# A change to a kernel

A Trainium2 kernel in raw Bass. Each change is traced through the code before it is run; then its result is given, and at the end why.

## The inputs

From the reference program:

~~~python
D_MODEL = 1024
BATCH = 1
SEQ = 256
DEPTH = 1
GRID_W = 64
CTX_LEN = 256
S5_WIDTH = 512
S5_GROUP = 16
S5_GROUPS = S5_WIDTH // S5_GROUP
S5_STATE = 64
SGU_WIDTH = 512
SGU_GROUPS = 8
SGU_GROUP_DIM = SGU_WIDTH // SGU_GROUPS
CHUNK = 128
FFN_HIDDEN = 2816
CONV_K = 3
N_BRANCH = 2
IN_WIDTH = S5_WIDTH + 2 * SGU_WIDTH + N_BRANCH * D_MODEL
N_MOD = 6
EPS = 1e-6
DT_MIN = 1e-3
DT_MAX = 1e-1
kernel_name = 'hybrid_s5_sgu_convffn_block'
~~~

The reference program's inputs, by name, type and shape:

~~~text
x: float32 [1, 256, 1024]
c: float32 [1, 1024]
ctx: float32 [1, 256, 1024]
c_ctx: float32 [1024]
w_ada: float32 [1, 1024, 6144]
b_ada: float32 [1, 6144]
g_mix: float32 [1, 1024]
w_in: float32 [1, 1024, 3584]
s5_a_re: float32 [1, 2, 32, 64]
s5_a_im: float32 [1, 2, 32, 64]
s5_log_step: float32 [1, 2, 32]
s5_b_re: float32 [1, 2, 32, 64, 16]
s5_b_im: float32 [1, 2, 32, 64, 16]
s5_c_re: float32 [1, 2, 32, 16, 64]
s5_c_im: float32 [1, 2, 32, 16, 64]
s5_d: float32 [1, 512]
s5_w_glu: float32 [1, 512, 512]
s5_b_glu: float32 [1, 512]
sgu_ln_g: float32 [1, 512]
sgu_ln_b: float32 [1, 512]
sgu_w: float32 [1, 8, 128, 128]
sgu_b: float32 [1, 8, 128]
w_proj_a: float32 [1, 512, 1024]
w_proj_b: float32 [1, 512, 1024]
b_gate: float32 [1, 2048]
w_out: float32 [1, 1024, 1024]
g_ffn: float32 [1, 1024]
w_up: float32 [1, 1024, 5632]
conv_w: float32 [1, 3, 3, 5632]
conv_b: float32 [1, 5632]
w_down: float32 [1, 2816, 1024]
g_final: float32 [1024]
~~~

## The kernel

This version passes the check below. Parts that the changes do not touch are left out, as marked.

~~~python
from contextlib import ExitStack
import numpy as np
import concourse.bass as bass
from concourse import mybir
F32 = mybir.dt.float32
ALU = mybir.AluOpType
ACT = mybir.ActivationFunctionType
P = 128
D = 1024
KD = D // P
TOK = 256
GRID_W = 64
GRID_H = TOK // GRID_W
S5W = 512
KS = S5W // P
G, H, N = 32, 16, 64
PAIRS = G // 2
CT = 32
NCT = P // CT
T = 8
CH = TOK // T
LAGS = 2 * T - 1
FFN = 2816
KF = FFN // P
NMOD = 6
EPS = 1e-6
TWO_PI = 2.0 * np.pi
ROUND_MAGIC = 12582912.0
RING = 4
UNIT = 2048
U_INU, U_ADA1, U_V, U_ZU, U_LOOP = 0, 2, 4, 6, 8
LOOPS = 4
PART1, PART2 = 2, 1
U_GLU = U_LOOP + 4 * LOOPS
U_PROJ = U_GLU + 1
U_OUT = U_PROJ + 8
UNITS = U_OUT + 8
BLK = 8
USLOTS = 11
UP_ROUNDS = KF // USLOTS
_PK = {}
_at = 0
for _name, _w in [("c", KD), ("c_ctx", KD), ("b_ada", NMOD * KD), ("g_mix", KD), ("g_ffn", KD), ("g_final", KD),
                  ("b_gate", 2 * KD), ("b_glu", KS), ("s5_d", KS), ("conv_b", 2 * KF), ("pick", 2), ("conv_w", 2 * KF * 9)]:
    _PK[_name] = (_at, _at + _w)
    _at += _w
PKW = _at
DP = 2 * PAIRS
S5RAW = DP * 2 + DP * H * 4
def build(nc, x_t, ctx_t, pk, s5raw, log_step, early_w, ring_w, up_w, ln, sgu_w, sgu_b, out):
    with ExitStack() as ctx:
        def sb(name, n):
            return ctx.enter_context(nc.sbuf_tensor(name, [P, n], F32))
        def sem(name):
            return ctx.enter_context(nc.semaphore(name))
        bank = [ctx.enter_context(nc.psum_tensor(f"bank{i}", [P, 512], F32)) for i in range(8)]
        s5_region = sb("s5_region", 8192 + 9216 + 4096 + 4096)
        w_in_s5 = s5_region[:, 0:8192].rearrange("p (d r q m) -> p d r q m", d=2, r=2, q=PAIRS)
# ... lines 59 to 61 left out
        m_region = s5_region[:, 17408:17408 + 4096]
# ... lines 63 to 65 left out
        e_region = s5_region[:, 21504:21504 + 4096]
# ... lines 67 to 70 left out
        up_ring = s5_region[:, 0:USLOTS * UNIT].rearrange("p (s n) -> p s n", s=USLOTS)
        x_region = sb("x_region", KD * TOK)
        x_sb = x_region[:, :].rearrange("p (k t) -> p k t", k=KD)
        carry = x_region[:, :].rearrange("p (c s) -> p c s", c=2 * DP)
        ctx_region = sb("ctx_region", KD * TOK)
        ctx_sb = ctx_region[:, :].rearrange("p (k t) -> p k t", k=KD)
        u_chunk = ctx_region[:, :].rearrange("p (g c) -> p g c", g=G)
# ... lines 78 to 91 left out
        ring = ring_region[:, :].rearrange("p (s n) -> p s n", s=RING)
        ffn_act = ring_region[:, 0:KF * TOK].rearrange("p (j t) -> p j t", j=KF)
# ... lines 94 to 101 left out
        squares = z_region[:, 1024:2048].rearrange("p (b n) -> p b n", b=2)
        y_b = z_u
        wide_same, wide_cross = z_region[:, 1024:1536], z_region[:, 1536:2048]
        y_a = z_region[:, 1024:2048].rearrange("p (m t) -> p m t", m=KS)
        entering = merge_tmp.rearrange("p b t -> p (b t)")[:, 0:(BLK - 1) * 2 * DP].rearrange("p (b c) -> p b c", c=2 * DP)
        sgu_b_sb = sb("sgu_b_sb", 512)[:, :].rearrange("p (j q) -> p j q", j=4)
        rstd = sb("rstd", 512)
        pk_sb = sb("pk_sb", PKW)
# ... lines 110 to 125 left out
        def par(name):
            a, b = _PK[name]
            return pk_sb[:, a:b]
        early = [gate_region[:, k * UNIT:(k + 1) * UNIT] for k in range(2)] + \
                [s5_region[:, k * UNIT:(k + 1) * UNIT] for k in range(4)] + [ring[:, 2, :], ring[:, 3, :]]
        u_dram = nc.dram_tensor("u_scratch", [KS, P, T, 2 * CH], F32)
        k_dram = nc.dram_tensor("k_scratch", [KS, P, LAGS * H], F32)
        s_pk, s_raw, s_x, s_ctx = sem("pk_loaded"), sem("s5_raw_loaded"), sem("x_loaded"), sem("ctx_loaded")
        s_ls = sem("log_step_loaded")
        s_ring = [sem(f"ring_loaded{i}") for i in range(RING)]
        s_unit = sem("unit_multiplied")
        s_up = [sem(f"up_loaded{i}") for i in range(USLOTS)]
        s_up_used = sem("up_used")
        s_const, s_pad = sem("constants_set"), sem("pad_zeroed")
        s_sq, s_sq_used = sem("squares_ready"), sem("squares_used")
        s_stat, s_std, s_rstd = sem("stat_summed"), sem("std_ready"), sem("rstd_ready")
        s_csilu = sem("c_silu_ready")
        s_early = [sem(f"early_unit_loaded{k}") for k in range(6)]
        s_cpad = sem("c_pad_zeroed")
        s_sqx = sem("squares_of_x_ready")
        s_rows, s_pick = sem("modulation_rows_ready"), sem("modulation_in_psum")
        s_ada_ps, s_mod1, s_scale1 = sem("ada_in_psum"), sem("mod1_ready"), sem("scale1_ready")
        s_norm, s_h = sem("normed_ready"), sem("h_ready")
# ... lines 149 to 152 left out
        s_u_ps, s_uf, s_u_out, s_uchunk = sem("u_in_psum"), sem("u_feat_ready"), sem("u_stored"), sem("u_chunk_loaded")
# ... lines 154 to 158 left out
        s_e_ps, s_e, s_scan = sem("e_in_psum"), sem("e_evacuated"), sem("scan_step")
        s_gate = sem("gate_ready")
        s_mod2, s_scale2 = sem("mod2_ready"), sem("scale2_ready")
        s_y8_ps, s_y8, s_y_tr = sem("y_by_chunk_in_psum"), sem("y_by_chunk_ready"), sem("y_transposed")
        s_y, s_ygelu = sem("y_with_skip_ready"), sem("y_gelu_ready")
        s_glu_ps, s_glu, s_ya = sem("glu_in_psum"), sem("glu_gate_ready"), sem("y_a_ready")
        s_pr_ps, s_mg = sem("proj_in_psum"), sem("merged_ready")
        s_xr = sem("x_reloaded")
        s_x1 = sem("x1_ready")
        s_norm2, s_h2 = sem("normed2_ready"), sem("h2_ready")
        s_up_ps, s_upsb, s_conv = sem("up_in_psum"), sem("up_evacuated"), sem("conv_tap")
        s_silu, s_act = sem("silu_ready"), sem("ffn_act_ready")
        s_dn_ps, s_x2, s_fin, s_stored = sem("down_in_psum"), sem("x2_ready"), sem("final_ready"), sem("out_stored")
# ... lines 172 to 174 left out
        PROJ_BANK = (4, 5, 7, 0)
        OUT_BANK = (1, 2, 4, 5)
        CONV_OPS = 18
        block = ctx.enter_context(nc.Block())
        def ring_ready(pe, u):
            pe.wait_ge(s_ring[u % RING], 16 * (u // RING + 1))
        @block.sync
        def _(sp):
            sp.dma_start(x_region[:, :], x_t).then_inc(s_x, 16)
            sp.dma_start(ctx_region[:, :], ctx_t).then_inc(s_ctx, 16)
            for u in range(2):
                sp.dma_start(ring[:, u, :], ring_w[u]).then_inc(s_ring[u], 16)
            for k in range(6):
                sp.dma_start(early[k], early_w[k]).then_inc(s_early[k], 16)
            for u in range(2, RING):
                sp.dma_start(ring[:, u, :], ring_w[u]).then_inc(s_ring[u], 16)
            sp.wait_ge(s_unit, RING)
            for u in range(RING, 2 * RING):
                sp.dma_start(ring[:, u % RING, :], ring_w[u]).then_inc(s_ring[u % RING], 16)
            full = UNITS // RING
            with sp.Fori(2, full) as i:
                for s in range(RING):
                    sp.wait_ge(s_unit, i * RING + (s - RING + 1))
                    sp.dma_start(ring[:, s, :], ring_w[bass.ds(i * RING + s, 1)].rearrange("a p n -> p (a n)")).then_inc(s_ring[s], 16)
            for u in range(full * RING, UNITS):
                sp.wait_ge(s_unit, u - RING + 1)
                sp.dma_start(ring[:, u % RING, :], ring_w[u]).then_inc(s_ring[u % RING], 16)
            sp.wait_ge(s_y8_ps, 2)
            for s in range(USLOTS):
                sp.dma_start(up_ring[:, s, :], up_w[s]).then_inc(s_up[s], 16)
            with sp.Fori(1, UP_ROUNDS + 1) as r:
                for s in range(USLOTS):
                    sp.wait_ge(s_up_used, r * USLOTS + (s - USLOTS + 1))
                    sp.dma_start(up_ring[:, s, :], up_w[bass.ds(r * USLOTS + s, 1)].rearrange("a p n -> p (a n)")).then_inc(s_up[s], 16)
            for m in range(KD):
                sp.wait_ge(s_fin, m + 1)
                sp.dma_start(out[:, m, :], x_sb[:, m, :]).then_inc(s_stored, 16)
            sp.wait_ge(s_stored, 16 * KD)
        @block.gpsimd
        def _(pool):
            pool.memset(ones[:, :], 1.0).then_inc(s_const, 1)
            pool.memset(c_pad, 0.0).then_inc(s_cpad, 1)
            pool.memset(ident[:, :], 0.0).then_inc(s_pool, 1)
            pool.wait_ge(s_pool, 1)
            pool.affine_select(out=ident[:, :], in_=ident[:, :], compare_op=ALU.not_equal, fill=1.0, base=0,
                               pattern=[[-1, P]], channel_multiplier=1).then_inc(s_const, 1)
            pool.memset(b_pad, 0.0).then_inc(s_pad, 1)
            pool.dma_start(sgu_b_sb[0:64, :, :], sgu_b[0:1].partition_broadcast(64)).then_inc(s_ln, 16)
            pool.dma_start(sgu_b_sb[64:128, :, :], sgu_b[1:2].partition_broadcast(64)).then_inc(s_ln, 16)
            pool.wait_ge(s_unit, U_V)
            pool.dma_start(ln_sb, ln.partition_broadcast(P)).then_inc(s_ln, 16)
            pool.dma_start(sgu_w_sb, sgu_w).then_inc(s_ln, 16)
            pool.wait_ge(s_y8_ps, 2)
            pool.dma_start(x_region[:, :], x_t).then_inc(s_xr, 16)
            pool.sem_inc(s_act, 2)
            with pool.Fori(0, KF // 2) as i:
                for b in range(2):
                    pool.wait_ge(s_silu, i * 2 + (b + 1))
                    pool.tensor_tensor(ffn_act[:, bass.ds(i * 2 + b, 1), :].rearrange("p a t -> p (a t)"), silu_sb[:, b, :],
                                       conv[:, b, TOK:2 * TOK], ALU.mult).then_inc(s_act, 1)
        @block.tensor
        def _(pe):
            pe.wait_ge(s_const, 1)
            for k in range(KD):
                pe.wait_ge(s_sq, k + 1)
                pe.wait_ge(s_sqx, k + 1)
                pe.matmul(bank[7][:, :], ones[:, :], squares[:, k % 2, :], start=(k == 0),
                          stop=(k == KD - 1)).then_inc(s_sq_used, 1)
            pe.wait_ge(s_csilu, 1)
            def modulation_rows(dst, unit, count):
                u3 = unit.rearrange("p (a k n) -> p k a n", a=2, k=KD)
                for k in range(KD):
                    c = k % NCT
                    mx = pe.matmul(dst[c * CT:(c + 1) * CT, :].rearrange("p (a n) -> p a n", a=2), c_pad[:, k, :], u3[:, k],
                                   start=(k < NCT), stop=(k >= KD - NCT), skip_group_check=True)
                mx.then_inc(count, 1)
            def first_rows(k):
                if k < 6:
                    pe.wait_ge(s_early[k], 16)
                else:
                    ring_ready(pe, U_ADA1 + k - 6)
                if k == 3:
                    pe.wait_ge(s_std, 1)
                elif k >= 4:
                    pe.wait_ge(s_mod1, k - 3)
                modulation_rows(bank[4 + k % 4][:, 0:2 * P], early[k], s_ada_ps)
            def first_pick(k):
                pe.wait_ge(s_rows, k + 1)
                for a in range(2):
                    mx = pe.matmul(bank[4 + k % 4][:, 2 * P + 2 * a:2 * P + 2 * a + 2], rows1[:, k % 2, a * P:(a + 1) * P], par("pick"),
                                   start=True, stop=True)
                mx.then_inc(s_pick, 1)
            def u_of_tile(k):
                pe.wait_ge(s_h, 2 * (k + 1))
                for m in range(KS):
                    if k == 0 and m % 2 == 0:
                        ring_ready(pe, U_INU + m // 2)
                    mx = pe.matmul(bank[m][:, :], ring[:, U_INU + m // 2, ((m % 2) * KD + k) * P:((m % 2) * KD + k + 1) * P],
                                   h_all[:, k, :], start=(k == 0), stop=(k == KD - 1))
                    if k == KD - 1:
                        mx.then_inc(s_unit, 1)
# ... lines 276 to 311 left out
            for i in range(2):
                u = U_ZU + i
                ring_ready(pe, u)
                for mm in range(2):
                    for k in range(KD):
                        mx = pe.matmul(bank[4 + i][:, mm * TOK:(mm + 1) * TOK], ring[:, u % RING, (mm * KD + k) * P:(mm * KD + k + 1) * P],
                                       h_x[:, k, :], start=(k == 0), stop=(k == KD - 1))
                mx.then_inc(s_unit, 1)
            pe.wait_ge(s_bpad, 1)
            pe.wait_ge(s_ca, 2)
            pe.wait_ge(s_v, 2)
            for q in range(PAIRS):
# ... lines 324 to 330 left out
                                       start=(d == 1 and r == 0), stop=(d == 0 and r == 1), skip_group_check=True)
                if q % 8 == 7:
                    mx.then_inc(s_k_ps, 1)
            pe.wait_ge(s_uchunk, 16 * T)
            for job in range(8):
                d, r, q0 = job // 4, (job // 2) % 2, 8 * (job % 2)
                if job < 4:
                    pe.wait_ge(s_uf, KS)
                else:
                    pe.wait_ge(s_e, job - 3)
                for q in range(q0, q0 + 8):
                    for g2 in range(2):
                        rhs = u_chunk[:, 2 * q + g2, :].rearrange("p (a c) -> p a c", a=2)
                        if d == 1:
                            rhs = rhs[:, :, ::-1]
                        mx = pe.matmul(bank[job % 4][g2 * N:(g2 + 1) * N, (q - q0) * 2 * CH:(q - q0 + 1) * 2 * CH],
                                       w_in_s5[:, d, r, q, g2 * N:(g2 + 1) * N], rhs, start=True, stop=True)
                mx.then_inc(s_e_ps, 1)
            pe.wait_ge(s_vn, 2)
            pe.wait_ge(s_ln, 64)
            pe.wait_ge(s_k, 2)
# ... lines 352 to 378 left out
            def later_rows(u):
                ring_ready(pe, u)
                modulation_rows(mod_rows, ring[:, u % RING, :], s_unit)
            def later_pick(n):
                pe.wait_ge(s_rows, KD + n + 1)
                for mm in range(2):
                    mx = pe.matmul(bank[3][:, 2 * n + mm:2 * n + mm + 1], rows2[:, n % 2, mm * P:(mm + 1) * P], par("pick")[:, 0:1],
                                   start=True, stop=True)
                mx.then_inc(s_pick, 1)
# ... lines 388 to 421 left out
            for m in range(KS):
# ... lines 423 to 426 left out
                if m == 1:
                    mx.then_inc(s_glu_ps, 1)
            mx.then_inc(s_unit, 1)
            pe.wait_ge(s_mod2, 1)
            for m in range(KD):
                um = U_PROJ + 4 * (m // 4)
                ub, ua = um + 2, um + 3
                if m % 2 == 0:
                    later_rows(um + (m % 4) // 2)
                dst = bank[PROJ_BANK[m % 4]]
                if m >= 4:
                    pe.wait_ge(s_mg, m - 3)
                elif m == 0:
                    pe.wait_ge(s_gate, 4 * LOOPS + 1)
                elif m == 3:
                    pe.wait_ge(s_y, 2 * KS)
                if m % 4 == 0:
                    ring_ready(pe, ub)
                    ring_ready(pe, ua)
                for half, (u, src) in enumerate(((ub, y_b), (ua, y_a))):
                    if m == 0 and half == 1:
                        pe.wait_ge(s_ya, KS)
                    for k in range(KS):
                        mx = pe.matmul(dst[:, (1 - half) * TOK:(2 - half) * TOK], ring[:, u % RING, ((m % 4) * KS + k) * P:((m % 4) * KS + k + 1) * P],
                                       src[:, k, :], start=(k == 0), stop=(k == KS - 1))
                    if m % 4 == 3 and half == 0:
                        mx.then_inc(s_unit, 1)
                mx.then_inc(s_unit if m % 4 == 3 else s_pr_ps, 1)
                if m % 2 == 1:
                    later_pick(2 * LOOPS + m // 2)
            for i in range(4):
                later_rows(U_OUT + 2 * i)
                u = U_OUT + 2 * i + 1
# ... lines 460 to 462 left out
                for mm in range(2):
                    for k in range(KD):
                        mx = pe.matmul(bank[OUT_BANK[i]][:, mm * TOK:(mm + 1) * TOK], ring[:, u % RING, (mm * KD + k) * P:(mm * KD + k + 1) * P],
                                       merged[:, k, :], start=(k == 0), stop=(k == KD - 1))
                mx.then_inc(s_unit, 1)
                later_pick(2 * LOOPS + 4 + i)
            for k in range(KD):
                pe.wait_ge(s_sq, KD + k + 1)
                pe.matmul(bank[6][:, 0:TOK], ones[:, :], squares[:, k % 2, 0:TOK], start=(k == 0),
                          stop=(k == KD - 1)).then_inc(s_sq_used, 1)
            pe.wait_ge(s_h2, KD)
            with pe.Fori(0, UP_ROUNDS) as r:
                for s in range(USLOTS):
                    pe.wait_ge(s_up[s], r * 16 + 16)
                    pe.wait_ge(s_upsb, r * USLOTS + max(1, s - 1))
                    for half in range(2):
                        for k in range(KD):
                            mx = pe.matmul(bank[s % 3][:, half * TOK:(half + 1) * TOK], up_ring[:, s, (half * KD + k) * P:(half * KD + k + 1) * P],
                                           h2[:, k, :], start=(k == 0), stop=(k == KD - 1))
                    mx.then_inc(s_up_used, 1)
            pe.wait_ge(s_h2, KD)
            for k in range(KF):
                s = k // 2
                if k % 2 == 0:
                    pe.wait_ge(s_up[s], 16 * (UP_ROUNDS + 1))
                pe.wait_ge(s_act, k + 3)
                for m in range(KD):
                    mx = pe.matmul(bank[4 + m // 2][:, (m % 2) * TOK:(m % 2 + 1) * TOK],
                                   up_ring[:, s, (k % 2) * D + m * P:(k % 2) * D + (m + 1) * P], ffn_act[:, k, :],
                                   start=(k == 0 and m % 2 == 0), stop=(k == KF - 1), skip_group_check=True)
                    if k == KF - 1 and m % 2 == 1:
                        mx.then_inc(s_dn_ps, 1)
            for k in range(KD):
                pe.wait_ge(s_sq, 2 * KD + k + 1)
                pe.matmul(bank[3][:, 0:TOK], ones[:, :], squares[:, k % 2, 0:TOK], start=(k == 0),
                          stop=(k == KD - 1)).then_inc(s_sq_used, 1)
        @block.scalar
        def _(act):
            act.sem_inc(s_gate, 1)
            act.sem_inc(s_upsb, 1)
            act.dma_start(pk_sb[:, :], pk).then_inc(s_pk, 16)
            act.dma_start(a_raw[:, 0:2 * DP], s5raw[:, 0:2 * DP]).then_inc(s_raw, 16)
            for g2 in range(2):
                act.dma_start(a_raw[g2 * N:(g2 + 1) * N, 2 * DP:3 * DP], log_step[g2:g2 + 1].partition_broadcast(N)).then_inc(s_ls, 16)
            act.dma_start(m_region[:, 2304:2304 + 1024], s5raw[:, 2 * DP:2 * DP + 1024]).then_inc(s_raw, 16)
            act.dma_start(e_region[:, 0:1024], s5raw[:, 2 * DP + 1024:2 * DP + 2048]).then_inc(s_raw, 16)
            act.wait_ge(s_ctx, 16)
            for k in range(KD):
                if k >= 2:
                    act.wait_ge(s_sq_used, k - 1)
                act.activation(squares[:, k % 2, 0:TOK], ctx_sb[:, k, :], ACT.Square).then_inc(s_sq, 1)
            act.wait_ge(s_sq_used, KD)
            act.activation(rstd[:, :], bank[7][:, :], ACT.Sqrt, scale=1.0 / D, bias=EPS).then_inc(s_std, 1)
            act.wait_ge(s_ls, 32)
            act.activation(small[:, 0:DP], a_raw[:, 2 * DP:3 * DP], ACT.Exp).then_inc(s_trig, 1)
            act.wait_ge(s_trig_in, 1)
            act.activation(small[:, 2 * DP:3 * DP], small[:, DP:2 * DP], ACT.Exp).then_inc(s_trig, 1)
            act.wait_ge(s_trig_in, 2)
            act.activation(small[:, 5 * DP:6 * DP], small[:, 4 * DP:5 * DP], ACT.Sin).then_inc(s_trig, 1)
            act.activation(small[:, 6 * DP:7 * DP], small[:, 4 * DP:5 * DP], ACT.Sin, scale=0.5).then_inc(s_trig, 1)
            act.wait_ge(s_pk, 16)
            act.wait_ge(s_cpad, 1)
            act.activation(c_silu.rearrange("p k v -> p v k"), pk_sb[:, 0:2 * KD].rearrange("p (v k) -> p v k", v=2),
                           ACT.Silu).then_inc(s_csilu, 1)
            def first_rows(k):
                act.wait_ge(s_ada_ps, k + 1)
                act.activation(rows1[:, k % 2, :], bank[4 + k % 4][:, 0:2 * P], ACT.Copy).then_inc(s_rows, 1)
            first_rows(0)
# ... lines 531 to 546 left out
            for d in range(2):
                for r in range(2):
                    for q0 in range(0, PAIRS, 4):
                        act.wait_ge(s_tr, job + 1)
                        act.activation(w_in_s5[:, d, r, q0:q0 + 4, :].rearrange("p q m -> p (q m)"), bank[4 + job % 2][:, :],
                                       ACT.Copy).then_inc(s_win, 1)
                        job += 1
                        if job == 4:
                            act.wait_ge(s_u_out, 16 * KS)
                            for tau in range(T):
                                act.dma_start(u_chunk[tau * H:(tau + 1) * H, :, :],
                                              u_dram[:, :, tau, :].rearrange("m (g h) c -> h (m g) c", h=H)).then_inc(s_uchunk, 16)
            for c in range(2):
                act.wait_ge(*((s_unit, U_V + 2) if c else (s_v_ps, 1)))
                act.activation(v_tok[:, c, :], bank[6 + c][:, :], ACT.Gelu_apprx_tanh).then_inc(s_v, 1)
            for i in range(2):
# ... lines 563 to 583 left out
            def gate_sigmoids(i):
                for b in range(2):
                    act.wait_ge(s_unit, i * 4 + (U_LOOP + 2 * b + 1))
                    act.activation(rows2[:, b, :], bank[3][:, 2 * P:4 * P], ACT.Copy).then_inc(s_rows, 1)
                    act.wait_ge(s_unit, i * 4 + (U_LOOP + 2 * b + 2))
                    for mm in range(2):
                        m = i * 4 + (2 * b + mm)
                        act.activation(gates[:, bass.ds(m, 1), :].rearrange("p a t -> p (a t)"), bank[4 + b][:, mm * TOK:(mm + 1) * TOK],
                                       ACT.Sigmoid, bias=par("b_gate")[:, bass.ds(m, 1)]).then_inc(s_gate, 1)
# ... lines 593 to 604 left out
            for m in range(KS):
                act.wait_ge(*((s_unit, U_GLU + 1) if m // 2 else (s_glu_ps, 1)))
                act.activation(glu_gate[:, m, :], bank[(2, 6)[m // 2]][:, (m % 2) * TOK:(m % 2 + 1) * TOK], ACT.Sigmoid,
                               bias=par("b_glu")[:, m:m + 1]).then_inc(s_glu, 1)
            for n in range(2 * LOOPS, 2 * LOOPS + 8):
                m = n - 2 * LOOPS
                u = U_PROJ + 4 * (m // 2) + m % 2 if m < 4 else U_OUT + 2 * (m - 4)
                act.wait_ge(s_unit, u + 1)
                act.activation(rows2[:, n % 2, :], bank[3][:, 2 * P:4 * P], ACT.Copy).then_inc(s_rows, 1)
            for k in range(KD):
                act.wait_ge(s_x1, k + 1)
# ... lines 616 to 644 left out
        def _(dve):
            count = [0]
            def mark(ins):
                count[0] += 1
                ins.then_inc(s_dve, 1)
            def settle():
                dve.wait_ge(s_dve, count[0])
            def tt(o, a, b, op):
                mark(dve.tensor_tensor(o, a, b, op))
            def ts(o, a, s1, s2, op0, op1=None):
                mark(dve.tensor_scalar(o, a, s1, s2, op0, op1) if op1 is not None else dve.tensor_scalar(o, a, s1, None, op0))
            def col(i):
                return small[:, i * DP:(i + 1) * DP]
            are, aim = a_raw[:, 0:DP], a_raw[:, DP:2 * DP]
            dt, re_dt, mag, phase, red, sin, sinh = (col(i) for i in range(7))
            t0, t1, t2, t3, k_re, k_im, den, turns = (col(i) for i in range(7, 15))
            dve.wait_ge(s_x, 16)
            for k in range(KD):
                if k >= 2:
                    dve.wait_ge(s_sq_used, k - 1)
                dve.tensor_tensor(squares[:, k % 2, TOK:2 * TOK], x_sb[:, k, :], x_sb[:, k, :], ALU.mult).then_inc(s_sqx, 1)
            dve.wait_ge(s_raw, 48)
            dve.wait_ge(s_trig, 1)
            dve.tensor_tensor(re_dt, are, dt, ALU.mult).then_inc(s_trig_in, 1)
            tt(phase, aim, dt, ALU.mult)
# ... lines 670 to 685 left out
                cur = nxt
            settle()
            dve.tensor_scalar(red, cur, float(np.float32(3.1415925)), float(np.float32(-3.1415925)), ALU.min, ALU.max).then_inc(s_trig_in, 1)
            dve.wait_ge(s_trig, 4)
            tt(t0, sinh, sinh, ALU.mult)
            settle()
            ts(t1, t0, -2.0, 1.0, ALU.mult, ALU.add)
# ... lines 693 to 716 left out
            def cmul(o_re, o_im, a_re, a_im, b_re, b_im, s_a, s_b):
                tt(s_a, a_re, b_re, ALU.mult)
                tt(s_b, a_im, b_im, ALU.mult)
                settle()
                tt(o_re, s_a, s_b, ALU.subtract)
                settle()
                tt(s_a, a_re, b_im, ALU.mult)
                tt(s_b, a_im, b_re, ALU.mult)
                settle()
                tt(o_im, s_a, s_b, ALU.add)
                settle()
            sa = scratch[:, 0:DP * H].rearrange("p (c h) -> p c h", h=H)
            sb_ = scratch[:, DP * H:2 * DP * H].rearrange("p (c h) -> p c h", h=H)
            def over_h(a):
                return a.unsqueeze(2).broadcast_to([P, DP, H])
            cmul(b_bar[:, 0], b_bar[:, 1], over_h(k_re), over_h(k_im), b_raw[:, 0], b_raw[:, 1], sa, sb_)
            for lo, n in ((1, 1), (2, 2), (4, 4)):
                def lead(r):
                    return power[:, r, lo, :].unsqueeze(1).broadcast_to([P, n, DP])
                def rest_(r):
                    return power[:, r, 1:1 + n, :]
# ... lines 738 to 740 left out
            def over_q_h(r, d):
                pw = power[:, r, 0:T, d * PAIRS:(d + 1) * PAIRS]
                if d == 0:
                    pw = pw[:, ::-1, :]
                return pw.rearrange("p e c -> p c e").unsqueeze(3)
            s_big = scratch[:, 0:PAIRS * T * H].rearrange("p (q t h) -> p q t h", q=PAIRS, t=T)
            def w_source(d, r):
                def pw(x):
                    return over_q_h(x, d).broadcast_to([P, PAIRS, T, H])
                def bb(x):
                    return b_bar[:, x, d * PAIRS:(d + 1) * PAIRS, :].unsqueeze(2).broadcast_to([P, PAIRS, T, H])
                tt(w_src[:, d, r], bb(0), pw(r), ALU.mult)
                tt(s_big, bb(1), pw(1 - r), ALU.mult)
                settle()
                dve.tensor_tensor(w_src[:, d, r], w_src[:, d, r], s_big, ALU.add if r else ALU.subtract).then_inc(s_wsrc, 1)
                dve.wait_ge(s_wsrc, 2 * d + r + 1)
# ... lines 757 to 776 left out
                dve.tensor_scalar(scale1[:, k, :], mod1[:, k, 1, :], 1.0, par("g_mix")[:, k:k + 1], ALU.add, ALU.mult).then_inc(s_scale1, 1)
                if k % 2 == 1:
                    w_source(k // 4, (k // 2) % 2)
            dve.wait_ge(s_tr, 16)
            E1 = T + 1
            c_big = scratch[:, 0:PAIRS * E1 * H].rearrange("p (q t h) -> p q t h", q=PAIRS, t=E1)
            for d in range(2):
                def pe_(r):
                    pw_ = power[:, r, :, d * PAIRS:(d + 1) * PAIRS]
                    if d == 1:
                        pw_ = pw_[:, ::-1, :]
                    return pw_.rearrange("p e c -> p c e").unsqueeze(3).broadcast_to([P, PAIRS, E1, H])
                def cc(r):
                    return c_raw[:, r, d * PAIRS:(d + 1) * PAIRS, :].unsqueeze(2).broadcast_to([P, PAIRS, E1, H])
# ... lines 791 to 867 left out
            NJ = BLK - 1
# ... lines 869 to 912 left out
            for m in range(KS):
                dve.wait_ge(s_glu, m + 1)
                dve.tensor_tensor(y_a[:, m, :], y_gelu[:, m, :], glu_gate[:, m, :], ALU.mult).then_inc(s_ya, 1)
            dve.wait_ge(s_gate, 4 * LOOPS + 1)
            for m in range(KD):
                dve.wait_ge(*((s_unit, U_PROJ + 4 * (m // 4) + 4) if m % 4 == 3 else (s_pr_ps, m - m // 4 + 1)))
                src = bank[PROJ_BANK[m % 4]]
                t = merge_tmp[:, 0, :], merge_tmp[:, 1, :]
                tt(t[0], src[:, 0:TOK], gates[:, m, :], ALU.mult)
# ... lines 922 to 966 left out
                                                     op1=ALU.add).then_inc(s_conv, 1)
                            done += 1
            for m in range(KD):
                dve.wait_ge(s_dn_ps, m // 2 + 1)
                dve.scalar_tensor_tensor(out=x_sb[:, m, :], in0=bank[4 + m // 2][:, (m % 2) * TOK:(m % 2 + 1) * TOK],
                                         scalar=mod2[:, 3 * KD + m:3 * KD + m + 1], in1=x_sb[:, m, :], op0=ALU.mult, op1=ALU.add).then_inc(s_x2, 1)
            dve.wait_ge(s_x2, KD)
            dve.wait_ge(s_std, 3)
            mark(dve.reciprocal(rstd[:, 0:TOK], rstd[:, 0:TOK]))
            settle()
# ... lines 977 to 979 left out
_INS = [("x_t", [P, KD * TOK]), ("ctx_t", [P, KD * TOK]), ("pk", [P, PKW]), ("s5raw", [P, S5RAW]), ("log_step", [2, DP]),
        ("early_w", [6, P, UNIT]), ("ring_w", [UNITS, P, UNIT]), ("up_w", [3 * USLOTS, P, UNIT]), ("ln", [1, 4, TOK]), ("sgu_w", [P, 4, 2 * P]), ("sgu_b", [2, 4, P])]
def _tiles(w, m_per_unit):
    k, m = w.shape
    w = w.reshape(k // P, P, m // P // m_per_unit, m_per_unit, P)
    return w.transpose(2, 1, 3, 0, 4).reshape(m // P // m_per_unit, P, -1)
def _features(*vs):
    return [np.asarray(v).reshape(-1, P).T for v in vs]
def kernel(**inputs):
# ... lines 989 to 993 left out
    ada = _tiles(w_ada[:, 2 * D:], 2)
    w_u, w_zu, w_v, w_gate = w_in[:, :512], w_in[:, 512:1024], w_in[:, 1024:1536], w_in[:, 1536:]
    gate = _tiles(w_gate, 2)
    v_units = w_v.reshape(2, 4, P, 512).transpose(0, 2, 1, 3).reshape(2, P, UNIT)
    loop = np.stack([ada[:8], gate], axis=1).reshape(4 * LOOPS, P, UNIT)
    pa, pb = _tiles(a["w_proj_a"][0], 4), _tiles(a["w_proj_b"][0], 4)
    last = np.stack([ada[12:16], _tiles(a["w_out"][0], 2)], axis=1).reshape(8, P, UNIT)
    ring_w = np.concatenate([_tiles(w_u, 2), ada1[6:8], v_units, _tiles(w_zu, 2), loop, _tiles(a["s5_w_glu"][0], 4),
                             ada[8:10], pb[0:1], pa[0:1], ada[10:12], pb[1:2], pa[1:2], last], axis=0)
    up = w_up.reshape(KD, P, 2, KF, P).transpose(3, 1, 2, 0, 4).reshape(KF, P, UNIT)
    down = a["w_down"][0].reshape(KF // 2, 2, P, D).transpose(0, 2, 1, 3).reshape(KF // 2, P, UNIT)
    conv_w = a["conv_w"][0].reshape(9, 2 * KF, P).transpose(2, 1, 0).reshape(P, -1)
    pick = np.tile(np.eye(CT, 2, dtype=np.float32), (NCT, 1))
    pk = np.concatenate(_features(a["c"][0], a["c_ctx"], a["b_ada"][0], a["g_mix"][0], a["g_ffn"][0], a["g_final"], a["b_gate"][0],
                                  a["s5_b_glu"][0], a["s5_d"][0], a["conv_b"][0]) + [pick, conv_w], axis=1)
    def per_state(v):
        v = v.reshape(2, PAIRS, 2, N, -1)
        return v.transpose(2, 3, 0, 1, 4).reshape(P, -1)
    c_re, c_im = (a[n][0].transpose(0, 1, 3, 2) for n in ("s5_c_re", "s5_c_im"))
    s5raw = np.concatenate([per_state(v) for v in (a["s5_a_re"][0], a["s5_a_im"][0], a["s5_b_re"][0], a["s5_b_im"][0], c_re, c_im)], axis=1)
    log_step = a["s5_log_step"][0].reshape(2, PAIRS, 2).transpose(2, 0, 1).reshape(2, DP)
    def tokens_t(v):
        return v.reshape(TOK, KD, P).transpose(2, 1, 0).reshape(P, -1)
# ... lines 1017 to 1024 left out
    aps = [nc.dram_tensor(name, shape, F32, kind="ExternalInput").ap() for name, shape in _INS]
    out = nc.dram_tensor("out", [P, KD, TOK], F32, kind="ExternalOutput").ap()
# ... lines 1027 to 1031 left out
~~~

## The check

Each version is built for the chip and then run in the instruction-level simulator with its race detector on. The run must end, and the outputs must be finite and agree with the reference within bounds. A version can fail by a data race, a semaphore race, a deadlock, NaN or inf, wrong values, a read of memory that it has not written, or a refusal by the build. The simulator fills memory that was never written with NaN and refuses most reads of bytes that still belong to an earlier tile.

## Change 1, to the kernel above

~~~diff
--- before.py
+++ after.py
@@ -38,6 +38,7 @@
 BLK = 8
 USLOTS = 11
 UP_ROUNDS = KF // USLOTS
+DOWN_LAST = 6
 _PK = {}
 _at = 0
 for _name, _w in [("c", KD), ("c_ctx", KD), ("b_ada", NMOD * KD), ("g_mix", KD), ("g_ffn", KD), ("g_final", KD),
@@ -131,7 +132,7 @@
         u_dram = nc.dram_tensor("u_scratch", [KS, P, T, 2 * CH], F32)
         k_dram = nc.dram_tensor("k_scratch", [KS, P, LAGS * H], F32)
         s_pk, s_raw, s_x, s_ctx = sem("pk_loaded"), sem("s5_raw_loaded"), sem("x_loaded"), sem("ctx_loaded")
-        s_ls = sem("log_step_loaded")
+        s_ls, s_braw, s_craw = sem("log_step_loaded"), sem("s5_b_loaded"), sem("s5_c_loaded")
         s_ring = [sem(f"ring_loaded{i}") for i in range(RING)]
         s_unit = sem("unit_multiplied")
         s_up = [sem(f"up_loaded{i}") for i in range(USLOTS)]
@@ -142,7 +143,6 @@
         s_csilu = sem("c_silu_ready")
         s_early = [sem(f"early_unit_loaded{k}") for k in range(6)]
         s_cpad = sem("c_pad_zeroed")
-        s_sqx = sem("squares_of_x_ready")
         s_rows, s_pick = sem("modulation_rows_ready"), sem("modulation_in_psum")
         s_ada_ps, s_mod1, s_scale1 = sem("ada_in_psum"), sem("mod1_ready"), sem("scale1_ready")
         s_norm, s_h = sem("normed_ready"), sem("h_ready")
@@ -182,15 +182,22 @@
         def _(sp):
             sp.dma_start(x_region[:, :], x_t).then_inc(s_x, 16)
             sp.dma_start(ctx_region[:, :], ctx_t).then_inc(s_ctx, 16)
+            sp.dma_start(m_region[:, 2304:2304 + 1024], s5raw[:, 2 * DP:2 * DP + 1024]).then_inc(s_braw, 16)
+            sp.dma_start(early[0], early_w[0]).then_inc(s_early[0], 16)
             for u in range(2):
                 sp.dma_start(ring[:, u, :], ring_w[u]).then_inc(s_ring[u], 16)
-            for k in range(6):
+            for k in range(1, 6):
                 sp.dma_start(early[k], early_w[k]).then_inc(s_early[k], 16)
             for u in range(2, RING):
                 sp.dma_start(ring[:, u, :], ring_w[u]).then_inc(s_ring[u], 16)
+            sp.dma_start(e_region[:, 0:1024], s5raw[:, 2 * DP + 1024:2 * DP + 2048]).then_inc(s_craw, 16)
             sp.wait_ge(s_unit, RING)
             for u in range(RING, 2 * RING):
                 sp.dma_start(ring[:, u % RING, :], ring_w[u]).then_inc(s_ring[u % RING], 16)
+            sp.wait_ge(s_u_out, 16 * KS)
+            for tau in range(T):
+                sp.dma_start(u_chunk[tau * H:(tau + 1) * H, :, :],
+                             u_dram[:, :, tau, :].rearrange("m (g h) c -> h (m g) c", h=H)).then_inc(s_uchunk, 16)
             full = UNITS // RING
             with sp.Fori(2, full) as i:
                 for s in range(RING):
@@ -236,8 +243,7 @@
         def _(pe):
             pe.wait_ge(s_const, 1)
             for k in range(KD):
-                pe.wait_ge(s_sq, k + 1)
-                pe.wait_ge(s_sqx, k + 1)
+                pe.wait_ge(s_sq, 2 * (k + 1))
                 pe.matmul(bank[7][:, :], ones[:, :], squares[:, k % 2, :], start=(k == 0),
                           stop=(k == KD - 1)).then_inc(s_sq_used, 1)
             pe.wait_ge(s_csilu, 1)
@@ -317,6 +323,23 @@
                         mx = pe.matmul(bank[4 + i][:, mm * TOK:(mm + 1) * TOK], ring[:, u % RING, (mm * KD + k) * P:(mm * KD + k + 1) * P],
                                        h_x[:, k, :], start=(k == 0), stop=(k == KD - 1))
                 mx.then_inc(s_unit, 1)
+            def chunk_inputs(job):
+                d, r, q0 = job // 4, (job // 2) % 2, 8 * (job % 2)
+                if job < 4:
+                    pe.wait_ge(s_uf, KS)
+                else:
+                    pe.wait_ge(s_e, job - 3)
+                for q in range(q0, q0 + 8):
+                    for g2 in range(2):
+                        rhs = u_chunk[:, 2 * q + g2, :].rearrange("p (a c) -> p a c", a=2)
+                        if d == 1:
+                            rhs = rhs[:, :, ::-1]
+                        mx = pe.matmul(bank[job % 4][g2 * N:(g2 + 1) * N, (q - q0) * 2 * CH:(q - q0 + 1) * 2 * CH],
+                                       w_in_s5[:, d, r, q, g2 * N:(g2 + 1) * N], rhs, start=True, stop=True)
+                mx.then_inc(s_e_ps, 1)
+            pe.wait_ge(s_uchunk, 16 * T)
+            for job in range(4):
+                chunk_inputs(job)
             pe.wait_ge(s_bpad, 1)
             pe.wait_ge(s_ca, 2)
             pe.wait_ge(s_v, 2)
@@ -331,21 +354,8 @@
                                        start=(d == 1 and r == 0), stop=(d == 0 and r == 1), skip_group_check=True)
                 if q % 8 == 7:
                     mx.then_inc(s_k_ps, 1)
-            pe.wait_ge(s_uchunk, 16 * T)
-            for job in range(8):
-                d, r, q0 = job // 4, (job // 2) % 2, 8 * (job % 2)
-                if job < 4:
-                    pe.wait_ge(s_uf, KS)
-                else:
-                    pe.wait_ge(s_e, job - 3)
-                for q in range(q0, q0 + 8):
-                    for g2 in range(2):
-                        rhs = u_chunk[:, 2 * q + g2, :].rearrange("p (a c) -> p a c", a=2)
-                        if d == 1:
-                            rhs = rhs[:, :, ::-1]
-                        mx = pe.matmul(bank[job % 4][g2 * N:(g2 + 1) * N, (q - q0) * 2 * CH:(q - q0 + 1) * 2 * CH],
-                                       w_in_s5[:, d, r, q, g2 * N:(g2 + 1) * N], rhs, start=True, stop=True)
-                mx.then_inc(s_e_ps, 1)
+            for job in range(4, 8):
+                chunk_inputs(job)
             pe.wait_ge(s_vn, 2)
             pe.wait_ge(s_ln, 64)
             pe.wait_ge(s_k, 2)
@@ -428,32 +438,28 @@
                     mx.then_inc(s_glu_ps, 1)
             mx.then_inc(s_unit, 1)
             pe.wait_ge(s_mod2, 1)
-            for m in range(KD):
-                um = U_PROJ + 4 * (m // 4)
-                ub, ua = um + 2, um + 3
-                if m % 2 == 0:
-                    later_rows(um + (m % 4) // 2)
-                dst = bank[PROJ_BANK[m % 4]]
-                if m >= 4:
-                    pe.wait_ge(s_mg, m - 3)
-                elif m == 0:
-                    pe.wait_ge(s_gate, 4 * LOOPS + 1)
-                elif m == 3:
-                    pe.wait_ge(s_y, 2 * KS)
-                if m % 4 == 0:
-                    ring_ready(pe, ub)
-                    ring_ready(pe, ua)
-                for half, (u, src) in enumerate(((ub, y_b), (ua, y_a))):
-                    if m == 0 and half == 1:
-                        pe.wait_ge(s_ya, KS)
-                    for k in range(KS):
-                        mx = pe.matmul(dst[:, (1 - half) * TOK:(2 - half) * TOK], ring[:, u % RING, ((m % 4) * KS + k) * P:((m % 4) * KS + k + 1) * P],
-                                       src[:, k, :], start=(k == 0), stop=(k == KS - 1))
-                    if m % 4 == 3 and half == 0:
-                        mx.then_inc(s_unit, 1)
-                mx.then_inc(s_unit if m % 4 == 3 else s_pr_ps, 1)
-                if m % 2 == 1:
-                    later_pick(2 * LOOPS + m // 2)
+            for i in range(4):
+                later_rows(U_PROJ + 2 * i)
+                u = U_PROJ + 2 * i + 1
+                ring_ready(pe, u)
+                for mm in range(2):
+                    m = 2 * i + mm
+                    dst = bank[PROJ_BANK[m % 4]]
+                    if m >= 4:
+                        pe.wait_ge(s_mg, m - 3)
+                    elif m == 0:
+                        pe.wait_ge(s_gate, 4 * LOOPS + 1)
+                    elif m == 3:
+                        pe.wait_ge(s_y, 2 * KS)
+                    for half, src in enumerate((y_b, y_a)):
+                        if m == 0 and half == 1:
+                            pe.wait_ge(s_ya, KS)
+                        for k in range(KS):
+                            t = (half * 2 + mm) * KS + k
+                            mx = pe.matmul(dst[:, (1 - half) * TOK:(2 - half) * TOK], ring[:, u % RING, t * P:(t + 1) * P],
+                                           src[:, k, :], start=(k == 0), stop=(k == KS - 1))
+                    mx.then_inc(s_unit if mm else s_pr_ps, 1)
+                later_pick(2 * LOOPS + i)
             for i in range(4):
                 later_rows(U_OUT + 2 * i)
                 u = U_OUT + 2 * i + 1
@@ -467,52 +473,51 @@
                 mx.then_inc(s_unit, 1)
                 later_pick(2 * LOOPS + 4 + i)
             for k in range(KD):
-                pe.wait_ge(s_sq, KD + k + 1)
+                pe.wait_ge(s_sq, 2 * KD + k + 1)
                 pe.matmul(bank[6][:, 0:TOK], ones[:, :], squares[:, k % 2, 0:TOK], start=(k == 0),
                           stop=(k == KD - 1)).then_inc(s_sq_used, 1)
-            pe.wait_ge(s_h2, KD)
             with pe.Fori(0, UP_ROUNDS) as r:
                 for s in range(USLOTS):
                     pe.wait_ge(s_up[s], r * 16 + 16)
                     pe.wait_ge(s_upsb, r * USLOTS + max(1, s - 1))
                     for half in range(2):
                         for k in range(KD):
+                            if s == 0 and half == 0:
+                                pe.wait_ge(s_h2, k + 1)
                             mx = pe.matmul(bank[s % 3][:, half * TOK:(half + 1) * TOK], up_ring[:, s, (half * KD + k) * P:(half * KD + k + 1) * P],
                                            h2[:, k, :], start=(k == 0), stop=(k == KD - 1))
                     mx.then_inc(s_up_used, 1)
-            pe.wait_ge(s_h2, KD)
-            for k in range(KF):
-                s = k // 2
+            def down(k, m):
+                mx = pe.matmul(bank[4 + m // 2][:, (m % 2) * TOK:(m % 2 + 1) * TOK],
+                               up_ring[:, k // 2, (k % 2) * D + m * P:(k % 2) * D + (m + 1) * P], ffn_act[:, k, :],
+                               start=(k == 0 and m % 2 == 0), stop=(k == KF - 1), skip_group_check=True)
+                if k == KF - 1 and m % 2 == 1:
+                    mx.then_inc(s_dn_ps, 1)
+            for k in range(KF - DOWN_LAST):
                 if k % 2 == 0:
-                    pe.wait_ge(s_up[s], 16 * (UP_ROUNDS + 1))
+                    pe.wait_ge(s_up[k // 2], 16 * (UP_ROUNDS + 1))
                 pe.wait_ge(s_act, k + 3)
                 for m in range(KD):
-                    mx = pe.matmul(bank[4 + m // 2][:, (m % 2) * TOK:(m % 2 + 1) * TOK],
-                                   up_ring[:, s, (k % 2) * D + m * P:(k % 2) * D + (m + 1) * P], ffn_act[:, k, :],
-                                   start=(k == 0 and m % 2 == 0), stop=(k == KF - 1), skip_group_check=True)
-                    if k == KF - 1 and m % 2 == 1:
-                        mx.then_inc(s_dn_ps, 1)
-            for k in range(KD):
-                pe.wait_ge(s_sq, 2 * KD + k + 1)
+                    down(k, m)
+            for m in range(KD):
+                for k in range(KF - DOWN_LAST, KF):
+                    if m == 0:
+                        if k % 2 == 0:
+                            pe.wait_ge(s_up[k // 2], 16 * (UP_ROUNDS + 1))
+                        pe.wait_ge(s_act, k + 3)
+                    down(k, m)
+            for k in range(KD):
+                pe.wait_ge(s_sq, 3 * KD + k + 1)
                 pe.matmul(bank[3][:, 0:TOK], ones[:, :], squares[:, k % 2, 0:TOK], start=(k == 0),
                           stop=(k == KD - 1)).then_inc(s_sq_used, 1)
         @block.scalar
         def _(act):
             act.sem_inc(s_gate, 1)
             act.sem_inc(s_upsb, 1)
-            act.dma_start(pk_sb[:, :], pk).then_inc(s_pk, 16)
             act.dma_start(a_raw[:, 0:2 * DP], s5raw[:, 0:2 * DP]).then_inc(s_raw, 16)
             for g2 in range(2):
                 act.dma_start(a_raw[g2 * N:(g2 + 1) * N, 2 * DP:3 * DP], log_step[g2:g2 + 1].partition_broadcast(N)).then_inc(s_ls, 16)
-            act.dma_start(m_region[:, 2304:2304 + 1024], s5raw[:, 2 * DP:2 * DP + 1024]).then_inc(s_raw, 16)
-            act.dma_start(e_region[:, 0:1024], s5raw[:, 2 * DP + 1024:2 * DP + 2048]).then_inc(s_raw, 16)
-            act.wait_ge(s_ctx, 16)
-            for k in range(KD):
-                if k >= 2:
-                    act.wait_ge(s_sq_used, k - 1)
-                act.activation(squares[:, k % 2, 0:TOK], ctx_sb[:, k, :], ACT.Square).then_inc(s_sq, 1)
-            act.wait_ge(s_sq_used, KD)
-            act.activation(rstd[:, :], bank[7][:, :], ACT.Sqrt, scale=1.0 / D, bias=EPS).then_inc(s_std, 1)
+            act.dma_start(pk_sb[:, :], pk).then_inc(s_pk, 16)
             act.wait_ge(s_ls, 32)
             act.activation(small[:, 0:DP], a_raw[:, 2 * DP:3 * DP], ACT.Exp).then_inc(s_trig, 1)
             act.wait_ge(s_trig_in, 1)
@@ -524,6 +529,8 @@
             act.wait_ge(s_cpad, 1)
             act.activation(c_silu.rearrange("p k v -> p v k"), pk_sb[:, 0:2 * KD].rearrange("p (v k) -> p v k", v=2),
                            ACT.Silu).then_inc(s_csilu, 1)
+            act.wait_ge(s_sq_used, KD)
+            act.activation(rstd[:, :], bank[7][:, :], ACT.Sqrt, scale=1.0 / D, bias=EPS).then_inc(s_std, 1)
             def first_rows(k):
                 act.wait_ge(s_ada_ps, k + 1)
                 act.activation(rows1[:, k % 2, :], bank[4 + k % 4][:, 0:2 * P], ACT.Copy).then_inc(s_rows, 1)
@@ -551,11 +558,6 @@
                         act.activation(w_in_s5[:, d, r, q0:q0 + 4, :].rearrange("p q m -> p (q m)"), bank[4 + job % 2][:, :],
                                        ACT.Copy).then_inc(s_win, 1)
                         job += 1
-                        if job == 4:
-                            act.wait_ge(s_u_out, 16 * KS)
-                            for tau in range(T):
-                                act.dma_start(u_chunk[tau * H:(tau + 1) * H, :, :],
-                                              u_dram[:, :, tau, :].rearrange("m (g h) c -> h (m g) c", h=H)).then_inc(s_uchunk, 16)
             for c in range(2):
                 act.wait_ge(*((s_unit, U_V + 2) if c else (s_v_ps, 1)))
                 act.activation(v_tok[:, c, :], bank[6 + c][:, :], ACT.Gelu_apprx_tanh).then_inc(s_v, 1)
@@ -607,9 +609,7 @@
                 act.activation(glu_gate[:, m, :], bank[(2, 6)[m // 2]][:, (m % 2) * TOK:(m % 2 + 1) * TOK], ACT.Sigmoid,
                                bias=par("b_glu")[:, m:m + 1]).then_inc(s_glu, 1)
             for n in range(2 * LOOPS, 2 * LOOPS + 8):
-                m = n - 2 * LOOPS
-                u = U_PROJ + 4 * (m // 2) + m % 2 if m < 4 else U_OUT + 2 * (m - 4)
-                act.wait_ge(s_unit, u + 1)
+                act.wait_ge(s_unit, U_PROJ + 2 * (n - 2 * LOOPS) + 1)
                 act.activation(rows2[:, n % 2, :], bank[3][:, 2 * P:4 * P], ACT.Copy).then_inc(s_rows, 1)
             for k in range(KD):
                 act.wait_ge(s_x1, k + 1)
@@ -658,12 +658,7 @@
             are, aim = a_raw[:, 0:DP], a_raw[:, DP:2 * DP]
             dt, re_dt, mag, phase, red, sin, sinh = (col(i) for i in range(7))
             t0, t1, t2, t3, k_re, k_im, den, turns = (col(i) for i in range(7, 15))
-            dve.wait_ge(s_x, 16)
-            for k in range(KD):
-                if k >= 2:
-                    dve.wait_ge(s_sq_used, k - 1)
-                dve.tensor_tensor(squares[:, k % 2, TOK:2 * TOK], x_sb[:, k, :], x_sb[:, k, :], ALU.mult).then_inc(s_sqx, 1)
-            dve.wait_ge(s_raw, 48)
+            dve.wait_ge(s_raw, 16)
             dve.wait_ge(s_trig, 1)
             dve.tensor_tensor(re_dt, are, dt, ALU.mult).then_inc(s_trig_in, 1)
             tt(phase, aim, dt, ALU.mult)
@@ -686,6 +681,13 @@
                 cur = nxt
             settle()
             dve.tensor_scalar(red, cur, float(np.float32(3.1415925)), float(np.float32(-3.1415925)), ALU.min, ALU.max).then_inc(s_trig_in, 1)
+            dve.wait_ge(s_ctx, 16)
+            dve.wait_ge(s_x, 16)
+            for k in range(KD):
+                if k >= 2:
+                    dve.wait_ge(s_sq_used, k - 1)
+                for src, off in ((ctx_sb, 0), (x_sb, TOK)):
+                    dve.tensor_tensor(squares[:, k % 2, off:off + TOK], src[:, k, :], src[:, k, :], ALU.mult).then_inc(s_sq, 1)
             dve.wait_ge(s_trig, 4)
             tt(t0, sinh, sinh, ALU.mult)
             settle()
@@ -729,6 +731,7 @@
             sb_ = scratch[:, DP * H:2 * DP * H].rearrange("p (c h) -> p c h", h=H)
             def over_h(a):
                 return a.unsqueeze(2).broadcast_to([P, DP, H])
+            dve.wait_ge(s_braw, 16)
             cmul(b_bar[:, 0], b_bar[:, 1], over_h(k_re), over_h(k_im), b_raw[:, 0], b_raw[:, 1], sa, sb_)
             for lo, n in ((1, 1), (2, 2), (4, 4)):
                 def lead(r):
@@ -777,6 +780,7 @@
                 dve.tensor_scalar(scale1[:, k, :], mod1[:, k, 1, :], 1.0, par("g_mix")[:, k:k + 1], ALU.add, ALU.mult).then_inc(s_scale1, 1)
                 if k % 2 == 1:
                     w_source(k // 4, (k // 2) % 2)
+            dve.wait_ge(s_craw, 16)
             dve.wait_ge(s_tr, 16)
             E1 = T + 1
             c_big = scratch[:, 0:PAIRS * E1 * H].rearrange("p (q t h) -> p q t h", q=PAIRS, t=E1)
@@ -915,7 +919,7 @@
                 dve.tensor_tensor(y_a[:, m, :], y_gelu[:, m, :], glu_gate[:, m, :], ALU.mult).then_inc(s_ya, 1)
             dve.wait_ge(s_gate, 4 * LOOPS + 1)
             for m in range(KD):
-                dve.wait_ge(*((s_unit, U_PROJ + 4 * (m // 4) + 4) if m % 4 == 3 else (s_pr_ps, m - m // 4 + 1)))
+                dve.wait_ge(*((s_unit, U_PROJ + m + 1) if m % 2 else (s_pr_ps, m // 2 + 1)))
                 src = bank[PROJ_BANK[m % 4]]
                 t = merge_tmp[:, 0, :], merge_tmp[:, 1, :]
                 tt(t[0], src[:, 0:TOK], gates[:, m, :], ALU.mult)
@@ -996,10 +1000,11 @@
     gate = _tiles(w_gate, 2)
     v_units = w_v.reshape(2, 4, P, 512).transpose(0, 2, 1, 3).reshape(2, P, UNIT)
     loop = np.stack([ada[:8], gate], axis=1).reshape(4 * LOOPS, P, UNIT)
-    pa, pb = _tiles(a["w_proj_a"][0], 4), _tiles(a["w_proj_b"][0], 4)
+    pa, pb = _tiles(a["w_proj_a"][0], 2), _tiles(a["w_proj_b"][0], 2)
+    proj = np.stack([ada[8:12], np.concatenate([pb, pa], axis=2)], axis=1).reshape(8, P, UNIT)
     last = np.stack([ada[12:16], _tiles(a["w_out"][0], 2)], axis=1).reshape(8, P, UNIT)
     ring_w = np.concatenate([_tiles(w_u, 2), ada1[6:8], v_units, _tiles(w_zu, 2), loop, _tiles(a["s5_w_glu"][0], 4),
-                             ada[8:10], pb[0:1], pa[0:1], ada[10:12], pb[1:2], pa[1:2], last], axis=0)
+                             proj, last], axis=0)
     up = w_up.reshape(KD, P, 2, KF, P).transpose(3, 1, 2, 0, 4).reshape(KF, P, UNIT)
     down = a["w_down"][0].reshape(KF // 2, 2, P, D).transpose(0, 2, 1, 3).reshape(KF // 2, P, UNIT)
     conv_w = a["conv_w"][0].reshape(9, 2 * KF, P).transpose(2, 1, 0).reshape(P, -1)
~~~

### Trace

1. The diff in order.
 - A constant `DOWN_LAST = 6`.
 - New `s_braw` and `s_craw`; `s_sqx` goes.
 - SP: the b load into `m_region`, `early[0]` first, the c load into `e_region`, then a wait on `s_u_out` and eight `u_chunk` loads ahead of the ring `Fori`.
 - PE statistics: one wait, `s_sq >= 2*(k+1)`.
 - PE: jobs 0-3 of `chunk_inputs` (banks 0-3) move before the K matmuls; jobs 4-7 stay behind them.
 - PE projection: units carry b and a halves together; `s_unit`/`s_pr_ps` split by `mm`.
 - PE: later `s_sq` bases 2*KD and 3*KD; `s_h2` waits inside the up loop; down matmuls regrouped.
 - ACT: Square loop gone, Sqrt after Silu, `u_chunk` loads gone, one formula for `rows2`.
 - DVE: `s_raw >= 16`, both squares after `red`, `s_braw`, `s_craw`, a new projection wait.
 - Host: `proj` packing.

2. Do the raw loads still reach their readers? `s_raw` now has one DMA of 16, covering `are` and `aim`. The b bytes go to `m_region[:, 2304:3328]`; `dve.wait_ge(s_braw, 16)` stands before the `cmul` that reads `b_raw`. The c bytes go to `e_region[:, 0:1024]`; `dve.wait_ge(s_craw, 16)` stands before `cc`. Each semaphore has a single DMA, so full 16 means landed, as the Trainium skill's DMA page requires. `early[2..5]` lie in `s5_region` 0:8192, clear of 19712 and 21504.

3. Squares. At k=0 DVE writes the ctx half and x half of slot 0, giving `s_sq`=2; PE waits for 2. At k=2 DVE waits `s_sq_used >= 1`, so slot 0 has been read. At k=7 it waits 6 and `s_sq` reaches 16; PE waits 16. Later bases 16 and 24 fit eight increments per phase. The second and third phases' writers are partly left out, but they follow x1 and x2, which depend on this phase.

4. Could the new order cycle? ACT: Exp after `s_ls`, Exp after `s_trig_in` 1, Sin after 2, Silu, then `s_sq_used >= 8`. DVE: needs `s_raw` 16 and `s_trig` 1 (and any waits in the left-out lines), produces `s_trig_in` 2, then squares, needing the x and ctx loads and PE. PE needs `s_const` and `s_sq`. ACT needs nothing from a later DVE step, and PE takes `s_csilu` after its eight matmuls. No cycle appears.

5. What did the removed ACT loop also order? Formerly `s_trig >= 1` implied `s_sq_used >= 8`. Now DVE can write `scratch` while PE reads the last squares in `z_region[:, 1024:2048]`. `scratch` and `small` are defined in left-out lines. Needed scratch width is 16*9*16 = 2304, more than the 2048 columns of `z_region`, so `scratch` is not inside it. `small` is written throughout on both sides of the squares; its place is unprinted.

6. `u_chunk` on SP. It overwrites `ctx_region`. `s_u_out >= 64` follows the u stores, which follow `s_uf`, which follows matmuls waiting `s_h >= 16`; ctx reads by DVE precede those. Does SP stall a unit that PE needs first? Units 4-7 (V and ZU) are issued before the wait; unit 8 is first used in the loop after the chunk jobs. The eight loads give 128 = 16*T. No deadlock follows.

7. Early chunk jobs. They read `w_in_s5`, written by ACT under `s_win`. Formerly `pe.wait_ge(s_v, 2)` stood ahead. ZU matmuls write banks 4 and 5, where the transposes of jobs 14 and 15 were read by the ACT copies; PE likely sees `s_win` 16 in the left-out lines, which orders that write, since no printed wait there gives it. That covers the new reads too. Banks 0-3: `s_uf >= KS` is still waited.

8. Do K matmuls share banks 0-3? The line for their destination is left out. The wait `s_v, 2` ahead of them is for the emptying of banks 6 and 7, which fits K in those banks. Job 4 writes bank 0 after `s_e >= 1`, and K is already issued, so evacuation of K before e, or after, cannot block.

9. Does e evacuation overwrite c? `e_region[:, 0:1024]` holds c until DVE has produced `s_ca` 2. Previously `s_e_ps` implied that, since PE waited `s_ca` first; now job 0 may signal sooner. The evacuating engine's lines are left out. On DVE it follows the c reads, and is ordered if DVE has waited for them or drained. On ACT behind a K copy waiting `s_k_ps`, it is ordered too. On ACT ahead of K, with no other wait that covers DVE's c reads, it would race. This stays open; nothing printed decides it.

10. Projection units. `U_PROJ`=25. i=0: rows give `s_unit` 26, m=0 gives `s_pr_ps` 1, m=1 gives 27. DVE m=1 waits 25+1+1=27. i=1: 28, then 29; m=3 waits 29. i=3: 32, 33; m=7 waits 33. Even m=6 waits `s_pr_ps` 4, the fourth. ACT waits 26, 28, 30, 32, then 34 for unit 33. Each matches its rows unit.

11. Ring and packing. Unit 29 waits `s_unit >= 26`, when unit 25 (same slot) is consumed. Each `_tiles(.., 2)` unit has 2*4*128=1024 columns, b before a, so `t = (half*2+mm)*KS+k` ranges 0-15. Units stay 8, ending at 33, so `UNITS` is 41. PROJ bank reuse keeps `s_mg >= m-3`. `later_rows(i+1)` follows `later_pick`, which waited for ACT's copy of bank 3.

12. Up loop. Banks 1 and 2 held output projections; is `s_h2 >= 1` enough? h2 needs the second statistics, which sum all eight x1 squares, so those banks are read. Half 0 of s=0 waits up to 8 before the second half and later slots.

13. Down loop. k=0..15 go over all m; then m=0 takes k=16..21 with waits on `s_up[8..10]` and `s_act` to 24, reachable as 2+22. `start` only at k=0 with even m clears a bank; odd m then overwrites clear bits, as the Trainium skill's PSUM page describes. m=1, k=21 gives `s_dn_ps` 1, when bank 4 is finished and PE moves on to bank 5 on completion order. DVE reads bank 4 only.

14. Forecast. No certain fault emerges. The riskiest access is e evacuation over c (step 9), whose deciding lines are unprinted; the riskiest printed one is the early read of `u_chunk`, closed by `pe.wait_ge(s_uchunk, 16 * T)`. A pass is the likelier result, with a data race as the alternative.

Verdict before the run: it passes the check (chance of passing: 70 in 100).

### Result

The version passed the check.

## Why change 1 passed

A near version failed with a data race:

~~~text
PsumBankConflict: PSUM bank conflict (core 0): DVE READ(bank4) and the earlier PE WRITE(bank4) both use PSUM bank 4, partitions 0-31, and nothing orders them: the earlier instruction is PE instruction #1540 and engine DVE is only synchronized with PE instructions through #1534.
Prior Instruction I-1934 :  PE Matmult out=[dt.float32@bank4_set+256:[[512, 128], [1, 256]]] in=[dt.float32@ring_region_set+5376:[[8192, 128], [1, 256]], dt.float32@s5_region_set+21632:[[25600, 128], [1, 128]]] start_tensor_calc=False stop_tensor_calc=True tile_size=(128, 128) tile_position=(0, 0)  update:S[down_in_psum]++1
[cut]
~~~

From that version to this one:

~~~diff
--- before.py
+++ after.py
@@ -492,5 +492,5 @@
                                up_ring[:, k // 2, (k % 2) * D + m * P:(k % 2) * D + (m + 1) * P], ffn_act[:, k, :],
                                start=(k == 0 and m % 2 == 0), stop=(k == KF - 1), skip_group_check=True)
-                if k == KF - 1:
+                if k == KF - 1 and m % 2 == 1:
                     mx.then_inc(s_dn_ps, 1)
             for k in range(KF - DOWN_LAST):
@@ -972,5 +972,5 @@
                             done += 1
             for m in range(KD):
-                dve.wait_ge(s_dn_ps, m + 1)
+                dve.wait_ge(s_dn_ps, m // 2 + 1)
                 dve.scalar_tensor_tensor(out=x_sb[:, m, :], in0=bank[4 + m // 2][:, (m % 2) * TOK:(m % 2 + 1) * TOK],
                                          scalar=mod2[:, 3 * KD + m:3 * KD + m + 1], in1=x_sb[:, m, :], op0=ALU.mult, op1=ALU.add).then_inc(s_x2, 1)
~~~

The easy place to break is the regrouped down projection. Tiles m and m+1 (m even) share `bank[4 + m // 2]`, and the last six k of each m now run one m after another. Tile m=0 is therefore complete while six matmuls for m=1 still have to write bank 4. Two lines keep this right: `if k == KF - 1 and m % 2 == 1:` signals only when both halves of a bank are done, and `dve.wait_ge(s_dn_ps, m // 2 + 1)` makes DVE wait for that signal.

The near version signalled after every m and waited `m + 1`. Its message names the pair: a DVE read of bank 4 against PE #1540, with DVE synchronized only through #1534. The six-instruction gap equals `DOWN_LAST`. The PE operands identify k=21, m=1: offset 5376 is 21\*256, 21632 is 10\*2048 + 1024 + 128, and the output is bank4+256. The read is likely the m=0 one, in the other half of the bank.

The rule comes from the message and from the Trainium skill's PSUM page: two engines on one bank and quadrant must be ordered even at disjoint columns. That page says hardware raises `PSUM_COLLISION` and colliding reads mostly return wrong data. On a chip: not run.

The trace in hindsight. Step 13 decided it: "m=1, k=21 gives s_dn_ps 1, when bank 4 is finished", after which DVE reads bank 4 while PE is on bank 5. Step 14 did not rank this place; it named `u_chunk` and the e evacuation instead. Recounted: 16 + 6 = 22 k tiles, `s_act` 2 + 22 = 24, `U_PROJ` 25, DVE waits 27, 29 and 33.

Steps 7, 8 and 9 rested on left-out lines, and step 8's placing of K in banks 6 and 7 is a guess. Step 5 left the place of `small` open. The pass says the race detector met no unordered pair at these places; it does not show which left-out line orders them, and it settles nothing about the chip.

To carry over. When matmuls are regrouped so that output tiles finish one after another, check whether two tiles share a PSUM bank, and let the reader wait until the last write to the whole bank, not to its own columns.
